# A change to a kernel

A Trainium2 kernel in raw Bass. Each change is traced through the code before it is run; then its result is given, and at the end why.

## The inputs

From the reference program:

~~~python
D_MODEL = 1024
BATCH = 1
SEQ = 256
DEPTH = 2
GRID_W = 64
CTX_LEN = 256
N_HEADS = 16
HEAD_DIM = D_MODEL // N_HEADS
NA_ROWS = 8
NA_COLS = 16
CONV_WIDTH = 3
FFN_HIDDEN = -(-8 * D_MODEL // (3 * 256)) * 256
EPS = 1e-6
NEG_INF = -1e30
DEPTH_2 = 1
N_ATTN_HEADS = 8
ATTN_HEAD_DIM = 64
KV_LATENT = 256
N_IDX_HEADS = 8
IDX_HEAD_DIM = 32
TOPK_MAX = 256
Q_BLOCK = 128
N_RWKV_HEADS = 8
RWKV_HEAD_DIM = 64
DECAY_LORA = 64
AAA_LORA = 64
GATE_LORA = 160
N_GROUPS = 4
EXPERTS_PER_GROUP = 8
N_EXPERTS = N_GROUPS * EXPERTS_PER_GROUP
D_EXPERT = 512
TOP_K_EXPERTS = 2
NORM_EPS = 1e-6
GN_EPS = 64e-5
ATTN_W = N_ATTN_HEADS * ATTN_HEAD_DIM
RWKV_W = N_RWKV_HEADS * RWKV_HEAD_DIM
IDX_Q_W = N_IDX_HEADS * IDX_HEAD_DIM
SHIFT_W = 3 * RWKV_W + DECAY_LORA + AAA_LORA + GATE_LORA
IN_SPLITS = (ATTN_W, KV_LATENT, IDX_Q_W, IDX_HEAD_DIM, N_IDX_HEADS, SHIFT_W, D_MODEL, D_MODEL)
IN_W = ATTN_W + KV_LATENT + IDX_Q_W + IDX_HEAD_DIM + N_IDX_HEADS + SHIFT_W + 2 * D_MODEL
def setup_inputs(seed=0):
    out = dict(first_inputs(seed))
    for name, value in second_inputs(seed + 1).items():
        if name != "x":
            out[name + "_2"] = value
    return out
def setup_inputs(seed=0):
    import zlib
    import numpy as np
    out = dict(_drawn_inputs(seed))
    spreads = {}
    factors = {'attn_q_norm': 8.0,
     'attn_k_norm': 8.0,
     'attn_rpb': 60.301,
     'mix_norm_g_2': 4.759,
     'kv_norm_g_2': 64.0,
     'q_norm_g_2': 64.0,
     'k_norm_g_2': 64.0,
     'rwkv_w2_2': 52.704,
     'rwkv_a0_2': 8.0,
     'rwkv_a2_2': 3.239,
     'rwkv_k_k_2': 64.0,
     'rwkv_k_a_2': 8.0,
     'rwkv_r_k_2': 2.752,
     'rwkv_ln_w_2': 64.0,
     'rwkv_ln_b_2': 64.0,
     'moe_norm_g_2': 22.905,
     'router_expert_bias_2': 64.0,
     'rwkv_w0_2': 8.0}
    for name, (base, spread) in spreads.items():
        noise = np.random.default_rng([zlib.crc32(name.encode()), seed]).standard_normal(out[name].shape)
        drawn = base * np.exp(spread * noise) if base else spread * noise
        out[name] = __import__('jax').numpy.asarray(drawn.astype(out[name].dtype))
    for name, factor in factors.items():
        out[name] = (out[name] * factor).astype(out[name].dtype)
    return out
~~~

## The kernel

This version passes the check below. Parts that the changes do not touch are left out, as marked.

~~~python
from contextlib import ExitStack
import numpy as np
import concourse.bass as bass
from concourse import mybir
F32 = mybir.dt.float32
ALU = mybir.AluOpType
ACT = mybir.ActivationFunctionType
AX = mybir.AxisListType
P = 128
D = 1024
KD = D // P
SEQ = 256
# ... lines 13 to 23 left out
NE = 32
EPG = 8
CAP = 64
EG = P // CAP
NGR = NE // EG
# ... lines 29 to 55 left out
    before, total = {}, 0
# ... lines 57 to 61 left out
def plan_stream():
    plan, owners, count, shared = {}, [], [0] * 11, {}
    for name, n, size, ring, _ in STREAM:
        first = []
# ... lines 66 to 70 left out
        for s in range(min(n, ring)):
            last = max(i for i in range(n) if i % ring == s)
# ... lines 73 to 95 left out
def build(nc, xin, ada, vecs, consts, colmask, dist, reset, rpb, rank_c, W, out):
    plan = plan_stream()
    MMB = count_products()
    with ExitStack() as ctx:
# ... lines 100 to 102 left out
        def sem(name):
            if name not in sems:
                sems[name] = ctx.enter_context(nc.semaphore(name))
            return sems[name]
        ring = sb("ring", RING)
        X = sb("X", 4096)
        A = sb("A", 20480)
# ... lines 110 to 116 left out
        SC = sb("SC", 1344)
        PS = ctx.enter_context(nc.psum_tensor("PS", [P, 8, 512], F32))
# ... lines 119 to 124 left out
        ident, ones, bo64 = con("ident"), con("ones"), con("bo64")
        eps, gn_eps, eps_q = (con("eps", i, i + 1) for i in range(3))
        def slot(stage, s, a, b, p0=0, p1=P):
            o = plan[stage]["size"] * (s % plan[stage]["ring"])
            return ring[p0:p1, o + a:o + b]
        def slot_landed(eng, stage, s, turn=0):
            r = s % plan[stage]["ring"]
            eng.wait_ge(sem(f"landed{r}"), plan[stage]["base"][r] + 16 * (turn + s // plan[stage]["ring"] + 1))
        def mod(layer, chunk, cond):
            o = layer * 96 + chunk * 2 + cond
            return MOD[:, o:o + 1]
# ... lines 136 to 192 left out
        PX, MX = X[:, 2048:3072], X[:, 3072:4096]
        YY = BB
        RHS, SA, ST = SC[:, 0:256], SC[:, 256:512], SC[:, 512:1024]
        DC = SC[:, 1024:1040]
        HM = A[:, 2048:4096]
        CTB = A[0:NE, 4096:4352]
# ... lines 199 to 207 stand in the diff
        RANK = SC[:, 0:64].rearrange("p (t e) -> p t e", t=2)
        IND = SC[:, 64:128].rearrange("p (t e) -> p t e", t=2)
        FLAG = ctx.enter_context(nc.sbuf_tensor("FLAG", [P, 1], mybir.dt.int32))
        LG = A[:, 5376:5504].rearrange("p (t e) -> p t e", t=2)
        ST3 = A[:, 15360:16896].rearrange("p (b t) -> p b t", b=3)
        SG = A[:, 6912:7936].rearrange("p (b t) -> p b t", b=2)
        TM = A[:, 7936:8448]
        MG = A[:, 8448:10496]
        RT = A[:, 5504:5888]
        CMB = A[:, 5888:5952].rearrange("p (t e) -> p t e", t=2)
        CT0 = A[:, 6144:6656]
# ... lines 219 to 230 left out
        def bias_of(a, u):
            if a["bias"] is not None:
# ... lines 233 to 255 left out
        def _(sp):
            def load(stage, n):
# ... lines 258 to 260 left out
                sp.dma_start(ring[:, s * pl["size"]:s * pl["size"] + size], W[stage][n]).then_inc(
                    sem(f"landed{s}"), 16)
            sp.wait_ge(sem("vecs_in"), 16)
            sp.wait_ge(sem("consts_in"), 16)
            sig = {name: k for name, _, _, _, k in STREAM}
            def consumed(name, i):
                if name == "qkv":
                    if i < 4:
                        sp.wait_ge(sem("hn_mm"), 4 * (i + 1))
                    else:
                        sp.wait_ge(sem("v_mm"), 4 * (i - 3))
                elif name == "kvup":
                    sp.wait_ge(sem("va_mm"), 2)
                else:
                    sp.wait_ge(sem("product"), MMB[name] + (sig[name] * (i + 1)))
            for name, n, size, rg, k in STREAM:
                if name == "conv":
                    sp.wait_ge(sem("ada_in3"), 16 * (4 - PE_G))
                for i in range(min(n, rg)):
                    prev = plan[name]["first"][i]
                    if prev is not None:
                        consumed(*prev)
                    if name in ("qkv", "win") and i == 5:
                        groups = PG_BASE[2 if name == "qkv" else 3]
                        sp.wait_ge(sem("ada_step"), 2 * KD * min(groups, PG_BASE[2]) + KD * (groups - min(groups, PG_BASE[2])))
                    load(name, i)
                if name != "moe":
# ... lines 288 to 290 left out
            with sp.Fori(1, NGR) as it:
                for s in range(6):
                    if s < 3:
                        sp.wait_ge(sem("gu_free"), it * 3 + (s - 2))
                    elif s == 3:
                        sp.wait_ge(sem("gu_mm"), it)
                    elif s == 4:
                        sp.wait_ge(sem("dn_free"), it)
                    else:
                        sp.wait_ge(sem("dn_mm"), it + 1)
# ... lines 301 to 309 stand in the diff
                for q in range(PARTS):
                    src = ada[n * PARTS + q]
                    if it is not None:
                        two = n < PG_BASE[2]
                        before = 2 * KD * min(n, PG_BASE[2]) + KD * max(n - PG_BASE[2], 0)
                        step = 2 * KD if two else KD
# ... lines 316 to 319 left out
            with pool.Fori(0, PG_BASE[2] - 1) as it:
# ... lines 321 to 325 left out
            pool.tensor_tensor(RPB.rearrange("p (r c) -> p r c", c=64), RPB.rearrange("p (r c) -> p r c", c=64),
                               CM.unsqueeze(1).to_broadcast([P, 96, 64]), ALU.add).then_inc(sem("bias_in"), 1)
# ... lines 328 to 331 left out
            with pool.Fori(0, NG - 1) as it:
# ... lines 333 to 337 left out
            mu = vec("mu").unsqueeze(2).to_broadcast([P, 15, SEQ])
# ... lines 339 to 345 left out
            pool.tensor_tensor(RP, RP, DF, ALU.add).then_inc(sem("mixed"), 2)
# ... lines 347 to 350 left out
            pool.dma_start(X[:, 2048:2240], rank_c).then_inc(sem("rank_in"), 16)
        @block.scalar
        def _(act):
# ... lines 354 to 361 left out
            act.activation(CS[:, :], vec("cs"), ACT.Silu).then_inc(sem("cond"), 1)
            slot_landed(act, "ada0", 0)
            act.dma_start(X[:, :], xin).then_inc(sem("x_in"), 16)
            act.wait_ge(sem("consts_in"), 16)
            act.wait_ge(sem("x_in"), 16)
            def norm(n):
                c0, layer, s2, cond = NORMS[n]
                T = s2 * SEQ
                for k in range(KD):
                    if n:
                        act.wait_ge(sem("res_done"), RB[RES[n - 1][0]] + (k + 1) * s2)
                    x = X[:, 0:s2 * 2048].rearrange("p (s k t) -> p k s t", k=KD, t=SEQ)[:, k]
# ... lines 374 to 376 left out
                act.activation(RN[:, 0:T], PS[:, 7, 0:T], ACT.Sqrt, bias=eps, scale=1.0 / D).then_inc(
                    sem("root_done"), 1)
                for k in range(KD):
                    for s in range(s2):
                        act.wait_ge(sem("scaled"), HB[n] + k * s2 + s + 1)
                        h = H[:, k * T + s * SEQ:k * T + (s + 1) * SEQ]
                        act.activation(h, h, ACT.Identity, bias=mod(layer, c0 + k, cond + s)).then_inc(
                            sem("h_ready"), 1)
            def ffn_in(l):
                T = 2 * SEQ if l == 0 else SEQ
                with act.Fori(0, 2) as it:
                    for s in range(11):
                        act.wait_ge(sem("product"), MMB[f"fin{l}"] + (it * 11 + (s + 1)))
                        b = s % 3
                        act.activation(ST3[:, b, 0:T], PS[:, 2 * b, 0:T], ACT.Silu).then_inc(sem("silu_done"), 1)
# ... lines 392 to 408 left out
            def attention(a):
                t, n, u0 = a["tag"], a["n"], a["u0"]
                KT_ = a["kc"] * P
                def evict(u):
# ... lines 413 to 415 left out
                    act.activation(a["pt"][:, u % 2, :], PS[:, 2 + u % 2, 0:KT_], ACT.Copy).then_inc(
                        sem(f"pt_{t}"), 1)
                for u in range(n):
                    act.wait_ge(sem(f"max_{t}"), u + 1)
                    if u >= 2:
                        act.wait_ge(sem(f"tr_{t}"), u - 1)
                    act.activation(a["p"][:, u % 2, :], PS[:, u % 2, 0:KT_], ACT.Exp, bias=NM[:, u % 2:u % 2 + 1],
                                   accum_out=SM[:, u % 2:u % 2 + 1]).then_inc(sem(f"exp_{t}"), 1)
                    if u >= 1:
# ... lines 425 to 447 stand in the diff
                    act.activation(CWB[:, b * 512:(b + 1) * 512], PS[:, b % 4, :], ACT.Copy).then_inc(sem("cw_copied"), 1)
                with act.Fori(0, NE // 2) as it:
                    for q in range(8):
                        if q < 7:
                            act.wait_ge(sem("gud_mm"), it * 7 + (q + 1))
                        else:
                            act.wait_ge(sem("gu_mm"), it + 1)
                        act.activation(SGM[:, (q % 4) * 256:(q % 4) * 256 + 256], PS[:, q % 4, 0:256], ACT.Silu).then_inc(
                            sem("m_silu"), 1)
            norm(0)
            for j in range(KD):
# ... lines 459 to 461 left out
                act.activation(CT[:, (j % 2) * 512:(j % 2) * 512 + 512], PS[:, 3 * (j % 2) + 1, :], ACT.Copy).then_inc(
# ... lines 463 to 469 left out
            for g in range(8):
                act.wait_ge(sem("v_mm"), g + 1)
                act.activation(V1[:, g % 4, (g // 4) * 512:(g // 4) * 512 + 512], PS[:, 5 + g % 3, :], ACT.Copy).then_inc(
# ... lines 473 to 477 left out
            for i in range(24):
# ... lines 479 to 483 left out
                act.activation(WIN[i], PS[:, i % 4, 0:SEQ], ACT.Copy).then_inc(sem("win_copied"), 1)
# ... lines 485 to 492 left out
            act.activation(SC3[:, 0:16], PS[:, 6, 256:272], ACT.Copy, scale=1.0 / 16.0).then_inc(sem("wi_done"), 1)
# ... lines 494 to 496 left out
            for t in range(2):
                act.wait_ge(sem("va_mm"), t + 1)
                act.activation(VA[:, t, :], PS[:, 6 + t, :], ACT.Copy).then_inc(sem("va_copied"), 1)
# ... lines 500 to 519 left out
            act.activation(GG, ps2(4), ACT.Copy).then_inc(sem("g_copied"), 1)
# ... lines 521 to 529 left out
            for i, dst in enumerate((BT, KT, VT)):
                act.wait_ge(sem("tok_mm"), i + 1)
                act.activation(dst, ps2((0, 2, 4)[i]), ACT.Copy).then_inc(sem("tok_copied"), 1)
            for lv in range(6):
                for b in range(2):
                    act.wait_ge(sem("p1_mm"), 2 * lv + b + 1)
                    act.activation(PX[:, b * 512:(b + 1) * 512], PS[:, b, :], ACT.Copy).then_inc(sem("p1_copied"), 1)
            for c in range(NCH):
                act.wait_ge(sem("rhs_mm"), c + 1)
                act.activation(RHS, PS[:, 0, 0:256], ACT.Copy).then_inc(sem("rhs_copied"), 1)
# ... lines 540 to 542 left out
                act.activation(SA, PS[:, 1, 0:256], ACT.Copy, scale=-1.0).then_inc(sem("sa_copied"), 1)
            act.wait_ge(sem("y_mm"), NCH)
            act.activation(YY, ps2(6), ACT.Copy).then_inc(sem("y_copied"), 1)
# ... lines 546 to 555 left out
            for b in range(4):
                act.wait_ge(sem("xt_mm"), b + 1)
                act.activation(XT[:, b // 2, (b % 2) * 512:(b % 2) * 512 + 512], PS[:, b, :], ACT.Copy).then_inc(
                    sem("xt_copied"), 1)
# ... lines 560 to 569 left out
        def _(pe):
# ... lines 571 to 601 left out
            def ffn(l):
# ... lines 603 to 621 left out
                with pe.Fori(0, 2) as it:
                    for s in range(4):
# ... lines 624 to 627 left out
                        for k in range(KF):
                            mm = pe.matmul(PS[:, s, 0:T], slot(stage, s, k * 128, k * 128 + 128),
                                           HID[:, k * T:(k + 1) * T], start=(k == 0), stop=(k == KF - 1))
                        mm.then_inc(sem("product"), 1)
            def out_proj(stage, rhs_of, T):
                s2 = T // SEQ
                for m in range(KD):
                    if m % 4 == 0:
                        slot_landed(pe, stage, m // 4)
                    if m >= 4:
                        pe.wait_ge(sem("res_done"), RB[stage] + (m - 3) * s2)
                    for k in range(KD):
                        mm = pe.matmul(PS[:, m % 4, 0:T],
                                       slot(stage, m // 4, k * 512 + (m % 4) * 128, k * 512 + (m % 4) * 128 + 128),
# ... lines 642 to 649 left out
            def attention(a):
                t, n, KC = a["tag"], a["n"], a["kc"]
                def scores(u):
                    h, tt = divmod(u, 2)
                    r = 64 * (h % 2)
                    if a["bias"] is not None:
# ... lines 656 to 660 left out
                    pe.matmul(PS[:, u % 2, 0:256], ident, bias_of(a, u), start=False, stop=True).then_inc(
                        sem(f"s_{t}"), 1)
                def turn(u):
                    pe.wait_ge(sem(f"p_{t}"), u + 1)
                    if u >= 2:
                        pe.wait_ge(sem(f"pt_{t}"), u - 1)
                    for kc in range(KC):
                        mm = pe.transpose(PS[:, 2 + u % 2, kc * P:(kc + 1) * P], a["p"][:, u % 2, kc * P:(kc + 1) * P],
                                          ident)
                    mm.then_inc(sem(f"tr_{t}"), 1)
# ... lines 671 to 682 left out
                for u in range(n):
                    if u + 1 < n:
                        scores(u + 1)
                    turn(u)
                    if u >= 1:
                        pv(u - 1)
                pv(n - 1)
            def pe_gathered():
# ... lines 691 to 722 stand in the diff
                        if k % 2 == 0:
                            slot_landed(pe, "moe", k // 2, it)
                        for g in range(2):
                            for e in range(EG):
                                w = (k % 2) * EG * D + e * D + g * 512
                                mm = pe.matmul(PS[CAP * e:CAP * (e + 1), g, :], XG[:, k * P + e * CAP:k * P + (e + 1) * CAP],
                                               slot("moe", k // 2, w, w + 512), start=(k == 0), stop=(k == KD - 1))
                        if k == KD - 1:
# ... lines 731 to 761 stand in the diff
                for t in range(2):
                    mm = pe.transpose(PS[0:NE, 5, t * P:(t + 1) * P], CMB[:, t, :], ident)
                mm.then_inc(sem("cmb_mm"), 1)
                pe.wait_ge(sem("cmb_copied"), 1)
                for e in range(NE):
                    if e % 2 == 0 and e >= 8:
                        pe.wait_ge(sem("cw_copied"), e // 2 - 3)
                    mm = pe.matmul(PS[:, (e // 2) % 4, (e % 2) * 256:(e % 2) * 256 + 256],
                                   ident[0:NE, e:e + 1].to_broadcast([NE, P]), CTB, start=True, stop=True)
# ... lines 771 to 773 left out
                pe.wait_ge(sem("zeros"), 1)
                for b in range(4):
                    pe.matmul(PS[:, 4 + b, :], ident, CT0, start=True, stop=True)
                with pe.Fori(0, NGR) as it:
                    def gate_up(e, q):
                        pe.wait_ge(sem("hm_done"), it * 8 + (4 * e + q + 1))
                        for g in range(2):
                            for k in range(KD):
                                if e == 0 and q == 0 and g == 0 and k % 2 == 0:
                                    slot_landed(pe, "moe", k // 2, it)
                                w = (k % 2) * EG * D + e * D + g * 512 + q * 128
                                mm = pe.matmul(PS[:, q, g * 256:g * 256 + 256], slot("moe", k // 2, w, w + 128),
                                               XN[:, k * SEQ:(k + 1) * SEQ], start=(k == 0), stop=(k == KD - 1))
                                if e == EG - 1 and q == 3 and g == 1 and k in (1, 3, 5):
                                    mm.then_inc(sem("gu_free"), 1)
                        mm.then_inc(sem("gu_mm" if e == EG - 1 and q == 3 else "gud_mm"), 1)
                    def down(e):
                        for m in range(KD):
                            for q in range(4):
                                if m == 0:
                                    pe.wait_ge(sem("hm_done"), it * 8 + (4 * e + q + 5))
                                if m == 0 and e == 0 and q % 2 == 0:
                                    slot_landed(pe, "moe", 4 + q // 2, it)
                                w = (q % 2) * EG * D + e * D + m * 128
                                mm = pe.matmul(PS[:, 4 + m // 2, (m % 2) * 256:(m % 2) * 256 + 256],
                                               slot("moe", 4 + q // 2, w, w + 128),
                                               HM[:, e * 1024 + q * 256:e * 1024 + q * 256 + 256],
                                               start=False, stop=False, skip_group_check=True)
                                if e == EG - 1 and m == KD - 1 and q == 1:
                                    mm.then_inc(sem("dn_free"), 1)
                        return mm
                    for e in range(EG):
                        for q in range(4):
                            gate_up(e, q)
                        mm = down(e)
                    mm.then_inc(sem("dn_mm"), 1)
# ... lines 810 to 812 left out
            for j in range(KD):
                slot_landed(pe, "conv", j)
                if j >= 2:
                    pe.wait_ge(sem("conv_done"), j - 1)
                for c in range(3):
                    for k in range(KD):
                        if j == 0 and c == 0:
                            h_wait(0, k)
                        mm = pe.matmul(PS[:, 3 * (j % 2) + c, :], slot("conv", j, k * 384 + c * 128, k * 384 + c * 128 + 128),
# ... lines 822 to 1068 left out
            for b in range(4):
# ... lines 1070 to 1073 left out
                mm.then_inc(sem("xt_mm"), 1)
# ... lines 1075 to 1080 left out
            pe.matmul(PS[:, 6, 2 * NE:3 * NE], ones, IND[:, 1, :], start=False, stop=True).then_inc(sem("ranked"), 1)
# ... lines 1082 to 1087 left out
        def _(dve):
# ... lines 1089 to 1099 left out
            dve.memset(SC3[:, 3:4], 0.0).then_inc(sem("dn_mm"), 1)
# ... lines 1101 to 1136 left out
            def norm(n):
# ... lines 1138 to 1141 left out
                for k in range(KD):
                    for s in range(s2):
                        a = n * 16 + 2 * k + cond + s
                        dve.scalar_tensor_tensor(out=H[:, k * T + s * SEQ:k * T + (s + 1) * SEQ],
                                                 in0=X[:, s * 2048 + k * SEQ:s * 2048 + (k + 1) * SEQ], scalar=AB[:, a:a + 1],
                                                 in1=RN[:, s * SEQ:(s + 1) * SEQ], op0=ALU.mult, op1=ALU.mult).then_inc(
                            sem("scaled"), 1)
            def residual(i):
                stage, c0, layer, s2 = RES[i]
                for m in range(KD):
# ... lines 1152 to 1156 left out
                    for s in range(s2):
                        xs = X[:, s * 2048 + m * SEQ:s * 2048 + (m + 1) * SEQ]
                        dve.scalar_tensor_tensor(out=xs, in0=PS[:, m % 4, s * SEQ:(s + 1) * SEQ],
                                                 scalar=mod(layer, c0 + m, (1 if layer == 2 else 0) + s), in1=xs,
                                                 op0=ALU.mult, op1=ALU.add).then_inc(sem("res_done"), 1)
            def ffn_in(l):
                T = 2 * SEQ if l == 0 else SEQ
                with dve.Fori(0, 2) as it:
# ... lines 1165 to 1177 left out
            def attention(a):
                t, n, KC = a["tag"], a["n"], a["kc"]
                def bias(u):
# ... lines 1181 to 1183 left out
                    dve.scalar_tensor_tensor(out=BI[:, u % 2, :], in0=DIST[:, tt, :], scalar=-(2.0 ** -(h + 1)),
                                             in1=SEL[:, tt, :], op0=ALU.mult, op1=ALU.add).then_inc(sem("bias_made"), 1)
                def row_max(u):
                    dve.wait_ge(sem(f"s_{t}"), u + 1)
                    dve.tensor_reduce(NM[:, u % 2:u % 2 + 1], PS[:, u % 2, 0:KC * P], AX.X, ALU.max, negate=True).then_inc(
# ... lines 1189 to 1197 left out
                if a["bias"] is not None:
# ... lines 1199 to 1201 left out
                for u in range(n):
                    if a["bias"] is not None and u + 2 < n:
                        bias(u + 2)
                    scale(u)
                    if u + 1 < n:
                        row_max(u + 1)
# ... lines 1208 to 1241 stand in the diff
                dve.wait_ge(sem("cw_copied"), 16)
                with dve.Fori(0, NE // 2) as it:
                    for e in range(2):
                        for q in range(4):
                            dve.wait_ge(sem("m_silu"), it * 8 + (4 * e + q + 1))
                            if q == 0:
                                dve.wait_ge(sem("dn_mm"), it + 1)
                            sg = SGM[:, q * 256:q * 256 + 256]
                            dve.tensor_tensor(sg, sg, CWB[:, bass.ds((it * 2 + e) * 256, 256)], ALU.mult).then_inc(
                                sem("place"), 1)
                            dve.wait_ge(sem("place"), it * 8 + (4 * e + q + 2))
# ... lines 1253 to 1258 stand in the diff
                ada_group(0, g)
            ada(0, 0, 16, (0,))
            norm(0)
            link(dve.memset(A[:, 9216:9732], 0.0))
            for j in range(KD):
                dve.wait_ge(sem("c_copied"), j + 1)
# ... lines 1265 to 1271 left out
                link(dve.scalar_tensor_tensor(out=T1, in0=Z[:, :, 1:257], scalar=w[1], in1=T1, op0=ALU.mult, op1=ALU.add))
                link(dve.scalar_tensor_tensor(out=T1, in0=Z[:, :, 2:258], scalar=w[2], in1=T1, op0=ALU.mult, op1=ALU.add))
# ... lines 1274 to 1303 left out
            for v in range(16):
# ... lines 1305 to 1309 left out
                dve.scalar_tensor_tensor(out=SCO[:, t, :], in0=RL[:, v % 4, :], scalar=SC3[:, v:v + 1], in1=prev[:, t, :],
                                         op0=ALU.mult, op1=ALU.add).then_inc(sem("scored"), 1)
# ... lines 1312 to 1361 left out
            for i, (dst, mask) in enumerate(((ABT, "strict"), (AKT, "strict"), (RBT, "incl"), (RKT, "incl"))):
# ... lines 1363 to 1367 left out
                for b in range(2):
                    dve.tensor_tensor(dst[:, b * 512:(b + 1) * 512].rearrange("p (c t) -> p c t", t=64),
                                      PS[:, b0 + b, :].rearrange("p (c t) -> p c t", t=64),
                                      con(mask).unsqueeze(1).to_broadcast([P, 8, 64]), ALU.mult).then_inc(sem("tri_masked"), 1)
# ... lines 1372 to 1401 left out
            dve.scalar_tensor_tensor(out=YY, in0=ps2(0), scalar=-1.0 / HD, in1=YY, op0=ALU.mult, op1=ALU.add).then_inc(
# ... lines 1403 to 1407 left out
            for m in range(4):
                sl = slice(m * 256, (m + 1) * 256)
                link(dve.tensor_scalar(YY[:, sl], YY[:, sl], vec("ln_w", m, m + 1), vec("ln_b", m, m + 1), ALU.mult, ALU.add))
            link(dve.tensor_tensor(YY, YY, BON, ALU.add))
            dve.wait_ge(sem("g_copied"), 1)
            dve.tensor_tensor(YY, YY, GG, ALU.mult).then_inc(sem("o_rwkv"), 1)
            for m in range(KD):
# ... lines 1415 to 1418 left out
                dve.tensor_tensor(MG[:, m * SEQ:(m + 1) * SEQ], TM[:, 0:256], TM[:, 256:512], ALU.add).then_inc(
# ... lines 1420 to 1425 left out
            link(dve.tensor_tensor(E, E, vec("e_bias").unsqueeze(1).to_broadcast([P, 2, NE]), ALU.add))
# ... lines 1427 to 1431 left out
            def wide(i, w):
                return two(i).unsqueeze(2).to_broadcast([P, 2, w])
            def first_max(v, w, m, dst):
                link(dve.tensor_reduce(two(m), v, AX.X, ALU.max))
                link(dve.tensor_tensor(dst, v, wide(m, w), ALU.is_equal))
                link(dve.tensor_scalar(dst, dst, -99.0, 99.0, ALU.mult, ALU.add))
                link(dve.tensor_tensor(dst, dst, con("iota", 0, w).unsqueeze(1).to_broadcast([P, 2, w]), ALU.add))
                link(dve.tensor_reduce(two(11), dst, AX.X, ALU.min))
# ... lines 1440 to 1443 left out
            link(dve.tensor_scalar(goh, goh, -NEG, NEG, ALU.mult, ALU.add))
            link(dve.tensor_tensor(E.rearrange("p t (g e) -> p t g e", g=4), E.rearrange("p t (g e) -> p t g e", g=4),
                                   goh.unsqueeze(3).to_broadcast([P, 2, 4, EPG]), ALU.add))
            first_max(E, NE, 2, oh[1])
            link(dve.scalar_tensor_tensor(out=E, in0=oh[1], scalar=-3e38, in1=E, op0=ALU.mult, op1=ALU.add))
            first_max(E, NE, 3, oh[2])
            dve.tensor_tensor(two(0), two(3), two(2), ALU.subtract).then_inc(sem("e_diff"), 1)
            dve.tensor_tensor(IND, oh[1], oh[2], ALU.add).then_inc(sem("indicated"), 1)
            dve.wait_ge(sem("ranked"), 1)
            dve.scalar_tensor_tensor(out=RANK, in0=PS[:, 6, 0:2 * NE].rearrange("p (t e) -> p t e", t=2), scalar=1.0,
                                     in1=IND, op0=ALU.add, op1=ALU.mult).then_inc(sem("place"), 1)
            dve.tensor_reduce(FLAG[:, :], PS[:, 6, 2 * NE:3 * NE], AX.X, ALU.max).then_inc(sem("counted"), 1)
            dve.wait_ge(sem("g_exp"), 1)
            link(dve.tensor_reduce(two(4), gexp, AX.X, ALU.add))
            dve.wait_ge(sem("e_exp"), 1)
            link(dve.scalar_tensor_tensor(out=two(5), in0=two(0), scalar=1.0, in1=two(4), op0=ALU.add, op1=ALU.mult))
            link(dve.reciprocal(two(6), two(5)))
            link(dve.tensor_tensor(two(7), two(6), two(0), ALU.mult))
            link(dve.tensor_tensor(oh[1], oh[1], wide(6, NE), ALU.mult))
            link(dve.tensor_tensor(oh[2], oh[2], wide(7, NE), ALU.mult))
            dve.tensor_tensor(CMB, oh[1], oh[2], ALU.add).then_inc(sem("combined"), 1)
            dve.memset(CT0, 0.0).then_inc(sem("zeros"), 1)
            dve.wait_ge(sem("combined"), 1)
            busiest = count_of(dve)
            with dve.If(busiest < CAP + 1):
# ... lines 1469 to 1479 stand in the diff
def columns(v):
    return v.reshape(-1, P).T
def tiles(w, per_slot):
    k, m = w.shape
    return w.reshape(k // P, P, m // (per_slot * P), per_slot * P).transpose(2, 1, 0, 3).reshape(
        m // (per_slot * P), P, -1)
# ... lines 1486 to 1488 left out
def host_consts():
    c = np.zeros((P, NCONST), np.float32)
# ... lines 1491 to 1494 left out
    put("ident", np.eye(P))
# ... lines 1496 to 1505 left out
    put("iota", np.broadcast_to(np.arange(32.0), (P, 32)))
# ... lines 1507 to 1515 left out
def kernel(**inp):
# ... lines 1517 to 1523 left out
    def shift_cols(w, axis):
        r_, k_, v_, wl, al, gl = np.split(w, [512, 1024, 1536, 1600, 1664], axis=axis)
        pad = np.zeros(w.shape[:axis] + (96,) + w.shape[axis + 1:], w.dtype)
# ... lines 1527 to 1596 left out
~~~

## The check

Each version is built for the chip and then run in the instruction-level simulator with its race detector on. The run must end, and the outputs must be finite and agree with the reference within bounds. A version can fail by a data race, a semaphore race, a deadlock, NaN or inf, wrong values, a read of memory that it has not written, or a refusal by the build. The simulator fills memory that was never written with NaN and refuses most reads of bytes that still belong to an earlier tile.

## Change 1, to the kernel above

~~~diff
--- before.py
+++ after.py
@@ -199,9 +199,9 @@
         CWB = A[:, 8192:16384]
         SGM = A[:, 4352:5376]
         XT = A[:, 2048:4096].rearrange("p (t d) -> p t d", t=2)
-        PG = A[:, 8192:12544].rearrange("p (t s) -> p t s", t=2)
+        PG = A[:, 8192:12288].rearrange("p (t s) -> p t s", t=2)
         PTS = A[:, 12544:16896]
-        PCW = A[:, 16896:18944]
+        PCW = [A[:, 0:2048], X[:, 2048:4096]]
         XG, HF, YS = A[:, 16896:17920], A[:, 17920:18432], A[:, 18432:19456]
         SGF, HTT = A[:, 19456:19968], A[:, 19968:20480]
         UPPER, IOTA64 = X[:, 2048:2176], X[:, 2176:2240]
@@ -301,9 +301,10 @@
                     sp.dma_start(ring[:, s * 4096:(s + 1) * 4096],
                                  W["moe"][bass.ds(it * 6 + s, 1), :, :].rearrange("a p n -> p (a n)")
                                  ).then_inc(sem(f"landed{s}"), 16)
-            sp.wait_ge(sem("y_out"), 8)
-            sp.dma_start(out, X[:, 0:2048]).then_inc(sem("stored"), 16)
-            sp.wait_ge(sem("stored"), 16)
+            for c in range(4):
+                sp.wait_ge(sem("y_out"), 2 * c + 2)
+                sp.dma_start(out[:, c * 512:(c + 1) * 512], X[:, c * 512:(c + 1) * 512]).then_inc(sem("stored"), 16)
+            sp.wait_ge(sem("stored"), 64)
         @block.gpsimd
         def _(pool):
             def group_loads(it, n):
@@ -425,23 +426,37 @@
                         evict(u - 1)
                 evict(n - 1)
             def act_gathered():
-                for t in range(2):
+                def pts_copies(t):
                     for b in range(4):
                         act.wait_ge(sem("pt_mm"), 4 * t + b + 1)
                         act.activation(PTS[:, 256 + b * 1024:256 + (b + 1) * 1024].rearrange(
                             "p (s k) -> p s k", k=SEQ)[:, :, t * P:(t + 1) * P],
-                            PS[:, b, :].rearrange("p (s k) -> p s k", k=P), ACT.Copy).then_inc(sem("pts_copied"), 1)
+                            PS[:, 4 + b, :].rearrange("p (s k) -> p s k", k=P), ACT.Copy).then_inc(sem("pts_copied"), 1)
+                def turn(it, first=False, last=False):
+                    act.wait_ge(sem("gu_mm"), it + 1)
+                    act.activation(SGF, PS[:, 0, :], ACT.Silu).then_inc(sem("m_silu"), 1)
+                    if first:
+                        pts_copies(0)
+                    if not last:
+                        act.wait_ge(sem("gathered"), it * 2 + 3)
+                        act.activation(XG[:, 0:512], PS[:, 2, :], ACT.Copy).then_inc(sem("xg_act"), 1)
+                    act.wait_ge(sem("ht_mm"), it + 1)
+                    act.activation(HF, PS[:, 0, :], ACT.Copy).then_inc(sem("hf_done"), 1)
+                    if first:
+                        pts_copies(1)
+                    if last:
+                        act.wait_ge(sem("dn_free"), NGR)
+                    else:
+                        act.wait_ge(sem("dn_mm"), it + 2)
+                    act.activation(YS[:, 0:512], PS[:, 2, :], ACT.Copy).then_inc(sem("ys_act"), 1)
                 act.wait_ge(sem("gathered"), 1)
                 act.activation(XG[:, 0:512], PS[:, 2, :], ACT.Copy).then_inc(sem("xg_act"), 1)
-                with act.Fori(0, NGR) as it:
-                    act.wait_ge(sem("gu_mm"), it + 1)
-                    act.activation(SGF, PS[:, 0, :], ACT.Silu).then_inc(sem("m_silu"), 1)
-                    act.wait_ge(sem("gathered"), it * 2 + 3)
-                    act.activation(XG[:, 0:512], PS[:, 2, :], ACT.Copy).then_inc(sem("xg_act"), 1)
-                    act.wait_ge(sem("ht_mm"), it + 1)
-                    act.activation(HF, PS[:, 0, :], ACT.Copy).then_inc(sem("hf_done"), 1)
-                    act.wait_ge(sem("dn_mm"), it + 2)
-                    act.activation(YS[:, 0:512], PS[:, 2, :], ACT.Copy).then_inc(sem("ys_act"), 1)
+                act.wait_ge(sem("gathered"), 2)
+                act.activation(XG[:, 512:1024], PS[:, 1, :], ACT.Copy).then_inc(sem("xg_dve"), 1)
+                turn(0, first=True)
+                with act.Fori(1, NGR - 1) as it:
+                    turn(it)
+                turn(NGR - 1, last=True)
             def act_dense():
                 for b in range(16):
                     act.wait_ge(sem("cw_mm"), b + 1)
@@ -691,32 +706,34 @@
                 def gather(p, half):
                     for c in range(4 * half, 4 * half + 4):
                         for t in range(2):
-                            mm = pe.matmul(PS[:, 2 + half, (c % 4) * P:(c % 4) * P + P], XT[:, t, c * P:(c + 1) * P],
+                            mm = pe.matmul(PS[:, 2 - half, (c % 4) * P:(c % 4) * P + P], XT[:, t, c * P:(c + 1) * P],
                                            PG[:, t, bass.ds(p * P, P)] if not isinstance(p, int) else PG[:, t, p * P:p * P + P],
                                            start=(t == 0), stop=(t == 1))
                     mm.then_inc(sem("gathered"), 1)
                 def scatter(p):
                     rhs = PTS[:, bass.ds(p * SEQ, SEQ)] if not isinstance(p, int) else PTS[:, p * SEQ:(p + 1) * SEQ]
                     for m in range(KD):
+                        if p is NGR and m == 4:
+                            pe.wait_ge(sem("ys_dve"), NGR)
                         mm = pe.matmul(PS[:, 4 + m // 2, (m % 2) * SEQ:(m % 2 + 1) * SEQ], YS[:, m * P:(m + 1) * P], rhs,
                                        start=False, stop=False, skip_group_check=True)
+                        if p is NGR and m % 2 and m < KD - 1:
+                            mm.then_inc(sem("scattered"), 1)
                     mm.then_inc(sem("scattered"), 1)
-                pe.wait_ge(sem("zeros"), 1)
-                for b in range(4):
-                    pe.matmul(PS[:, 4 + b, :], ident, CT0, start=True, stop=True)
-                for t in range(2):
+                def slot_turns(t):
                     pe.wait_ge(sem("pcw_made"), t + 1)
                     for b in range(4):
                         if t:
                             pe.wait_ge(sem("pts_copied"), b + 1)
                         for s in range(4):
-                            mm = pe.transpose(PS[:, b, s * P:(s + 1) * P], PCW[:, (4 * b + s) * P:(4 * b + s + 1) * P], ident)
+                            mm = pe.transpose(PS[:, 4 + b, s * P:(s + 1) * P], PCW[t][:, (4 * b + s) * P:(4 * b + s + 1) * P],
+                                              ident)
                         mm.then_inc(sem("pt_mm"), 1)
-                pe.wait_ge(sem("pts_copied"), 8)
-                pe.wait_ge(sem("xt_copied"), 4)
-                gather(0, 0)
-                gather(0, 1)
-                with pe.Fori(0, NGR) as it:
+                def down(it, q, half, e):
+                    w = (q % 2) * EG * D + e * D + half * 512
+                    return pe.matmul(PS[CAP * e:CAP * (e + 1), 2 + half, :], HF[:, q * P + e * CAP:q * P + (e + 1) * CAP],
+                                     slot("moe", 4 + q // 2, w, w + 512), start=(q == 0), stop=(q == 3))
+                def turn(it, first=False, last=False):
                     pe.wait_ge(sem("xg_act"), it + 1)
                     pe.wait_ge(sem("xg_dve"), it + 1)
                     for k in range(KD):
@@ -731,31 +748,57 @@
                             mm.then_inc(sem("gu_mm"), 1)
                         elif k % 2:
                             mm.then_inc(sem("gu_free"), 1)
-                    pe.wait_ge(sem("ys_act"), it + 1)
-                    pe.wait_ge(sem("ys_dve"), it + 1)
-                    scatter(it)
-                    gather(it + 1, 0)
+                    if first:
+                        slot_turns(0)
+                        pe.wait_ge(sem("place"), 5)
+                    else:
+                        pe.wait_ge(sem("ys_act"), it)
+                        pe.wait_ge(sem("ys_dve"), it)
+                        scatter(it)
+                    if not last:
+                        gather(it + 1, 0)
                     pe.wait_ge(sem("h_made"), it + 1)
                     for q in range(4):
                         mm = pe.transpose(PS[:, 0, q * P:(q + 1) * P], HTT[:, q * P:(q + 1) * P], ident)
                     mm.then_inc(sem("ht_mm"), 1)
-                    gather(it + 1, 1)
+                    if not last:
+                        gather(it + 1, 1)
+                    if first:
+                        slot_turns(1)
                     pe.wait_ge(sem("hf_done"), it + 1)
-                    pe.wait_ge(sem("xg_act"), it + 2)
-                    pe.wait_ge(sem("xg_dve"), it + 2)
-                    for q in range(4):
-                        if q % 2 == 0:
+                    if last:
+                        for q in (0, 2):
                             slot_landed(pe, "moe", 4 + q // 2, it)
                         for half in range(2):
-                            for e in range(EG):
-                                w = (q % 2) * EG * D + e * D + half * 512
-                                mm = pe.matmul(PS[CAP * e:CAP * (e + 1), 2 + half, :], HF[:, q * P + e * CAP:q * P + (e + 1) * CAP],
-                                               slot("moe", 4 + q // 2, w, w + 512), start=(q == 0), stop=(q == 3))
-                        if q == 1:
-                            mm.then_inc(sem("dn_free"), 1)
-                    mm.then_inc(sem("dn_mm"), 1)
-                pe.wait_ge(sem("ys_act"), NGR + 1)
-                pe.wait_ge(sem("ys_dve"), NGR + 1)
+                            for q in range(4):
+                                for e in range(EG):
+                                    mm = down(it, q, half, e)
+                            mm.then_inc(sem("dn_mm" if half else "dn_free"), 1)
+                    else:
+                        pe.wait_ge(sem("xg_act"), it + 2)
+                        for q in range(4):
+                            if q % 2 == 0:
+                                slot_landed(pe, "moe", 4 + q // 2, it)
+                            for half in range(2):
+                                for e in range(EG):
+                                    mm = down(it, q, half, e)
+                            if q == 1:
+                                mm.then_inc(sem("dn_free"), 1)
+                        mm.then_inc(sem("dn_mm"), 1)
+                    if first:
+                        pe.wait_ge(sem("pts_copied"), 8)
+                        for b in range(4):
+                            pe.matmul(PS[:, 4 + b, :], ident, CT0, start=True, stop=True)
+                pe.wait_ge(sem("zeros"), 3)
+                pe.wait_ge(sem("xt_copied"), 4)
+                pe.wait_ge(sem("place"), 3)
+                gather(0, 0)
+                gather(0, 1)
+                turn(0, first=True)
+                with pe.Fori(1, NGR - 1) as it:
+                    turn(it)
+                turn(NGR - 1, last=True)
+                pe.wait_ge(sem("ys_act"), NGR)
                 scatter(NGR)
             def pe_dense():
                 pe.wait_ge(sem("combined"), 1)
@@ -1208,34 +1251,45 @@
                     if u >= 5 and (u - 5) % 4 == 0:
                         out_copy((u - 5) // 4)
                 out_copy(n // 4 - 1)
+            def add_output(m):
+                xs = X[:, m * SEQ:(m + 1) * SEQ]
+                dve.scalar_tensor_tensor(out=xs, in0=PS[:, 4 + m // 2, (m % 2) * 256:(m % 2) * 256 + 256],
+                                         scalar=mod(2, 40 + m, 1), in1=xs, op0=ALU.mult, op1=ALU.add).then_inc(
+                    sem("y_out"), 1)
             def dve_gathered():
-                slots = NE * CAP
-                for t in range(2):
-                    pg = PG[:, t, 0:slots].rearrange("p (e s) -> p e s", e=NE)
-                    pcw = PCW.rearrange("p (e s) -> p e s", e=NE)
-                    iota = IOTA64.unsqueeze(1).to_broadcast([P, NE, CAP])
-                    dve.memset(PG[:, t, slots:slots + P], 0.0).then_inc(sem("place"), 1)
-                    dve.tensor_tensor(pg, iota, RANK[:, t, :].unsqueeze(2).to_broadcast([P, NE, CAP]),
+                def places(t, a, b):
+                    dve.tensor_tensor(PG[:, t, a * CAP:b * CAP].rearrange("p (e s) -> p e s", s=CAP),
+                                      IOTA64.unsqueeze(1).to_broadcast([P, b - a, CAP]),
+                                      RANK[:, t, a:b].unsqueeze(2).to_broadcast([P, b - a, CAP]),
                                       ALU.is_equal).then_inc(sem("place"), 1)
-                    dve.wait_ge(sem("place"), 2 * t + 3)
-                    if t:
-                        dve.wait_ge(sem("pt_mm"), 4)
-                    dve.tensor_tensor(pcw, pg, CMB[:, t, :].unsqueeze(2).to_broadcast([P, NE, CAP]), ALU.mult).then_inc(
-                        sem("pcw_made"), 1)
-                dve.memset(PTS[:, 0:SEQ], 0.0).then_inc(sem("ys_act"), 1)
-                dve.wait_ge(sem("pt_mm"), 8)
-                dve.memset(YS, 0.0).then_inc(sem("ys_dve"), 1)
-                dve.wait_ge(sem("ys_dve"), 1)
-                dve.wait_ge(sem("gathered"), 2)
-                dve.tensor_copy(XG[:, 512:1024], PS[:, 3, :]).then_inc(sem("xg_dve"), 1)
-                with dve.Fori(0, NGR) as it:
+                def turn(it, last=False):
                     dve.wait_ge(sem("m_silu"), it + 1)
                     dve.tensor_tensor(HTT, SGF, PS[:, 1, :], ALU.mult).then_inc(sem("h_made"), 1)
-                    dve.wait_ge(sem("gathered"), it * 2 + 4)
-                    dve.tensor_copy(XG[:, 512:1024], PS[:, 3, :]).then_inc(sem("xg_dve"), 1)
+                    if not last:
+                        dve.wait_ge(sem("gathered"), it * 2 + 4)
+                        dve.tensor_copy(XG[:, 512:1024], PS[:, 1, :]).then_inc(sem("xg_dve"), 1)
                     dve.wait_ge(sem("dn_mm"), it + 2)
                     dve.tensor_copy(YS[:, 512:1024], PS[:, 3, :]).then_inc(sem("ys_dve"), 1)
-                dve.wait_ge(sem("scattered"), NGR + 1)
+                dve.wait_ge(sem("place"), 1)
+                for t in range(2):
+                    places(t, 0, EG)
+                for t in range(2):
+                    places(t, EG, NE)
+                dve.wait_ge(sem("place"), 5)
+                dve.wait_ge(sem("xt_mm"), 4)
+                for t in range(2):
+                    dve.tensor_tensor(PCW[t].rearrange("p (e s) -> p e s", e=NE),
+                                      PG[:, t, :].rearrange("p (e s) -> p e s", e=NE),
+                                      CMB[:, t, :].unsqueeze(2).to_broadcast([P, NE, CAP]), ALU.mult).then_inc(
+                        sem("pcw_made"), 1)
+                turn(0)
+                with dve.Fori(1, NGR - 1) as it:
+                    turn(it)
+                turn(NGR - 1, last=True)
+                for m in range(KD):
+                    if m % 2 == 0:
+                        dve.wait_ge(sem("scattered"), NGR - 1 + m // 2 + 1)
+                    add_output(m)
             def dve_dense():
                 dve.wait_ge(sem("cmb_mm"), 1)
                 dve.tensor_copy(CTB, PS[0:NE, 5, 0:SEQ]).then_inc(sem("cmb_copied"), 1)
@@ -1253,6 +1307,8 @@
                             dve.tensor_tensor(HM[:, e * 1024 + q * 256:e * 1024 + q * 256 + 256], sg, PS[:, q, 256:512],
                                               ALU.mult).then_inc(sem("hm_done"), 1)
                 dve.wait_ge(sem("dn_mm"), NGR + 1)
+                for m in range(KD):
+                    add_output(m)
             for g in range(PE_G, 4):
                 if g == 3:
                     norm_root(0)
@@ -1469,11 +1525,6 @@
                 dve_gathered()
             with dve.Else():
                 dve_dense()
-            for m in range(KD):
-                xs = X[:, m * SEQ:(m + 1) * SEQ]
-                dve.scalar_tensor_tensor(out=xs, in0=PS[:, 4 + m // 2, (m % 2) * 256:(m % 2) * 256 + 256],
-                                         scalar=mod(2, 40 + m, 1), in1=xs, op0=ALU.mult, op1=ALU.add).then_inc(
-                    sem("y_out"), 1)
 def feature_major(a):
     t, f = a.shape
     return a.T.reshape(f // P, P, t).transpose(1, 0, 2).reshape(P, -1)
~~~

### Trace

1. Hunks in order.
- PG shrinks to A[8192:12288]. PCW becomes A[0:2048] and X[2048:4096].
- SP stores `out` in four column chunks on `y_out` 2, 4, 6, 8, and `stored` rises to 64.
- ACT peels its turns. The slot copies read banks 4 to 7, and ACT makes the first `xg_dve` increment.
- PE puts gather halves in banks 2 and 1 and moves the transposes to banks 4 to 7. It waits `zeros` >= 3, peels its turns and splits the last down product.
- DVE gets `add_output`, `places`, new PCW and peeled turns. The memsets of the PG tail, PTS head and YS go.
- The dense branch calls `add_output` itself, and the common tail is removed.

2. PG bounds. 32 * 64 = 2048 columns per t, 4096 in all, so A[8192:12288] fits. The largest gather is p = 15, reaching column 2048. The old p = 16 gather is guarded out by `if not last`, so the zeroed tail is not needed.

3. `place`. RANK gives 1. `places(t, 0, 2)` gives 2 and 3, and `places(t, 2, 32)` gives 4 and 5. PE waits 3 before gather(0) and 5 before gather(1). Both are correct counts.

4. PCW over the iota table. IOTA64 is X[2176:2240], inside PCW[1]. Does the overwrite precede a read? `dve.wait_ge(sem("place"), 5)` follows all four reads. UPPER belongs to the ranking whose completion DVE took through `ranked`. PCW[0] waits `xt_mm` 4. The definition of XN is left out, but the wait comes after the transposes that produce XT. XT itself is A[2048:4096], disjoint from PCW[0].

5. Bank 1 is shared by gather half 1 and the up product. In turn 0, gate/up waits `xg_dve` 1, ACT's copy from bank 1. DVE reads the product and raises `h_made`. PE waits on that before gather(1, 1), and DVE then copies bank 1 at `gathered` 4. The next gate/up waits `xg_dve` 2. A middle trip, it = 7, uses `h_made` 8, `gathered` 18 and `xg_dve` 9. The order closes.

6. `xg_dve` has two incrementing engines. ACT makes increment 1 before its `m_silu` 1. DVE waits `m_silu` 1 before making increment 2, so the increments are ordered.

7. Banks 2 and 3. A non-first trip waits `ys_act` it and `ys_dve` it before overwriting bank 2 by gather or bank 3 by down. Non-last trips also wait `xg_act` it+2 before down in bank 2. The last trip has no gather, and its earlier `ys_act` 15 covers bank 2. ACT reads bank 2 at `dn_free` 16, after half 0 has finished q = 3, while PE writes only bank 3. DVE reads bank 3 at `dn_mm` 17: initial memset 1 plus sixteen turns. The last trip is consistent.

8. Slot transposes. PE raises `gu_mm`, then turns t = 0 into banks 4 to 7, with `pt_mm` 1 to 4. ACT copies them before waiting `ht_mm`. PE does not wait on those copies until `slot_turns(1)`, so ACT can reach HF. For t = 1, `pts_copied` b+1 protects each bank. ACT does HF first, then copies at `pt_mm` 5 to 8. PE waits `pts_copied` 8 before the CT0 products clear banks 4 to 7. No cycle stands here, and the matmuls with start=True follow the transposes, so the later scatters accumulate on zero. The Trainium skill's PSUM page states that a first matmul clears the bits of its bank and quadrants; these four cover whole banks.

9. Scatter counts. Turns 1 to 15 raise `scattered` 15 times. The final scatter raises it after m = 1, 3, 5 and 7, giving 16 to 19. DVE waits 15 + m//2 + 1, so 16, 17, 18, 19. PTS offset for scatter(1) is 256, the first pair, and scatter(16) ends at 17 * 256 = 4352, the width of PTS. The final `ys_dve` 16 wait precedes m = 4. No trip reads PTS[0:256], so its lost memset is harmless.

10. Store and dense tail. Eight `y_out` increments release four chunks, each reading columns already added. The dense branch waits `dn_mm` 17 and then adds all m. Both branches keep eight increments.

11. `pe.wait_ge(sem("zeros"), 3)` stands before gather(0, 0). Which increments reach 3? The printed one is `dve.memset(CT0, 0.0).then_inc(sem("zeros"), 1)`. The diff adds none. Could unseen older lines give two? The code before the change waited `zeros` >= 1 directly before reading CT0 in the gathered branch, with no other wait on DVE's memset in front. `counted` comes before that memset in DVE order, so it cannot cover CT0. Two earlier increments would have met that wait before CT0 was written, a race in code that passes, if its gathered branch is exercised. Increments from another engine, if ordered neither with the memset's nor with the wait, would make the old wait ambiguous. DVE's lines after the memset are printed down to the branch and raise no `zeros`. The printed facts therefore point to a total of 1.

12. Consequence in the gathered branch. PE stops at `zeros` >= 3 with the value 1. ACT stops at `gathered` 1. DVE builds PG and PCW, then stops at `m_silu` 1. SP stops on the release of MoE slots. Nobody else can raise `zeros`. Whether the input takes this branch rests on busiest < 65, which the printed lines do not settle; the dense branch keeps `zeros` 1 and would run.

13. Weighing. The banks, counts and aliases traced in steps 2 to 10 close. The one item that does not is the threshold of 3 against one visible increment, and the old wait of 1 argues against hidden ones. It would be met before the first gather on every schedule that enters the branch. The doubt is in left-out increments and in the branch taken. The forecast is a hang with PE at the `zeros` wait.

Verdict before the run: it deadlocks (chance of passing: 38 in 100).

### Result

The version deadlocked.

~~~text
DeadlockException: Deadlock detected!
simulate(): machine quiescent with 20 timeline(s) still parked — deadlock:
  core 0 I-1480: parked on SemWait { wait: SyncWait { sync_type: semaphore, id: 209, ant_name: Some("gathered"), wait_mode: sem_ge_imm, wait_value: Some(1), wait_reg: None }, receive_overhead_ns: 8 }
  core 0 I-6145: parked on SemWait { wait: SyncWait { sync_type: semaphore, id: 244, ant_name: Some("zeros"), wait_mode: sem_ge_imm, wait_value: Some(3), wait_reg: None }, receive_overhead_ns: 12 }
  core 0 I-9316: parked on SemWait { wait: SyncWait { sync_type: semaphore, id: 212, ant_name: Some("m_silu"), wait_mode: sem_ge_imm, wait_value: Some(1), wait_reg: None }, receive_overhead_ns: 7 }
[cut]
~~~

## Trying a fix

Step 11 found this fault. The message has I-6145 parked on `zeros` with value 3, while only `memset(CT0, 0.0)` is printed as raising it; I-1480 waits `gathered` 1, as step 12 predicted. The wait must count that single increment. The list of 20 timelines is cut.

~~~diff
--- before.py
+++ after.py
@@ -790,5 +790,5 @@
                         for b in range(4):
                             pe.matmul(PS[:, 4 + b, :], ident, CT0, start=True, stop=True)
-                pe.wait_ge(sem("zeros"), 3)
+                pe.wait_ge(sem("zeros"), 1)
                 pe.wait_ge(sem("xt_copied"), 4)
                 pe.wait_ge(sem("place"), 3)
~~~

With `zeros` at 1, PE passes to the first gathers and still reads CT0 only after its memset, as in the passing version. The `gathered` wait shows that the gathered branch is taken, so its old threshold of 1 was exercised. The peeled turns now run for the first time. Their counts close on the printed lines; the remaining risk is a left-out reader or writer of A[0:2048] or X[2048:4096], which PCW now overwrites. Chance of passing: 87 in 100.

The patched version passed the check.

The pass confirms that one increment of `zeros` suffices, and that the peeled gathered turns end with right values in the simulator; the patched version was not run on a chip. The dense branch, whose tail now calls `add_output` itself, is not shown to have run. The patch cures the fault: PE still waits for the CT0 memset before it reads CT0. It takes back nothing of the change but the value 3.

## Why change 1 failed

The code and the message give the rule: a `wait_ge` whose value exceeds every increment that can arrive never ends. Before the change, the wait asked for the one increment that the CT0 memset makes. A chip would be harmed too: the Trainium skill's page on debugging hangs lists unsatisfiable semaphore waits as a cause of a kernel hang.

The trace in hindsight. The forecast was right, and by the true cause. Steps 11 and 12 decided it, and both hold where the runs test them. Step 11 used the old wait of 1 to argue against hidden increments, and step 12 named the stops of PE, ACT and DVE that the message shows. Step 11 rested partly on left-out lines, and step 12 left the branch open. The deadlock settles that the gathered branch was taken and that `zeros` stayed below 3. SP's stop in step 12 is not in the printed part of the message. The patched version, which differs only in this value, also bears out the gathered branch's order and counts of steps 3 to 10 in the simulator; the dense tail of step 10 is not shown to have run.

To carry over. When a change adds or moves a semaphore wait, alters its threshold or takes away an increment, add up every increment of that semaphore that can arrive without the wait having ended, and see that the sum reaches the threshold.
